# A change to a kernel

A Trainium2 kernel in raw Bass. Each change is traced through the code before it is run; then its result is given, and at the end why.

## The inputs

From the reference program:

~~~python
D_MODEL = 1024
BATCH = 1
SEQ = 512
DEPTH = 1
HEAD_DIM = 64
ATTN_HEADS = 8
ATTN_W = ATTN_HEADS * HEAD_DIM
CONV_W = 256
MEM_HEADS = 4
MEM_W = MEM_HEADS * HEAD_DIM
MIX_W = ATTN_W + CONV_W + MEM_W
N_MEM = 256
DILATED_PATTERNS = ((128, 1), (512, 4), (2048, 16))
ROPE_THETA = 500000.0
ROT_DIM = HEAD_DIM // 4
CONV_K = 31
FFN_CONV_K = 3
D_FF = 2816
IN_COLS = 3 * ATTN_W + 2 * CONV_W + MEM_W
SPLITS = (ATTN_W, 2 * ATTN_W, 3 * ATTN_W, 3 * ATTN_W + 2 * CONV_W)
NORM_EPS = 1e-6
NEG_INF = -1e30
DEPTH_2 = 2
FOX_HEADS = 8
NSA_HEADS = 8
NSA_KV_HEADS = 2
NSA_GROUP = NSA_HEADS // NSA_KV_HEADS
CMP_BLOCK = 32
CMP_STRIDE = 16
CMP_HIDDEN = 4 * HEAD_DIM
SEL_BLOCK = 64
SEL_TOPK = 16
WINDOW = 512
Q_BLOCK = 128
ROPE_DIM = HEAD_DIM // 4
D_FF_2 = 4 * D_MODEL
RMS_EPS = 1e-6
FORGET_BIAS_INIT = 3.0
FORCE_SCORE = 1e6
NEG_BIG = -1e30
FOX_W = FOX_HEADS * HEAD_DIM
NSA_W = NSA_HEADS * HEAD_DIM
KV_W = NSA_KV_HEADS * HEAD_DIM
D_IN = sum(SPLITS_2)
def setup_inputs(seed=0):
    out = dict(first_inputs(seed))
    for name, value in second_inputs(seed + 1).items():
        if name != "x":
            out[name + "_2"] = value
    return out
def setup_inputs(seed=0):
    import zlib
    import numpy as np
    out = dict(_drawn_inputs(seed))
    spreads = {}
    factors = {'mix_norm_g': 6.98,
     'mem_norm_g': 8.0,
     'q_norm_g': 8.0,
     'k_norm_g': 8.0,
     'mq_norm_g': 8.0,
     'mk_norm_g': 8.0,
     'conv_dw_b': 4.167,
     'conv_ln_g': 6.126,
     'conv_ln_b': 7.287,
     'ffn_norm_g': 3.717,
     'ffn_dw_b': 3.722,
     'norm_mix_2': 7.44,
     'b_forget_2': 5.378,
     'cmp_pos_2': 8.0,
     'cmp_b1_2': 8.0,
     'cmp_b2_2': 8.0,
     'norm_mlp_2': 3.831,
     'norm_final_2': 2.867}
    for name, (base, spread) in spreads.items():
        noise = np.random.default_rng([zlib.crc32(name.encode()), seed]).standard_normal(out[name].shape)
        drawn = base * np.exp(spread * noise) if base else spread * noise
        out[name] = __import__('jax').numpy.asarray(drawn.astype(out[name].dtype))
    for name, factor in factors.items():
        out[name] = (out[name] * factor).astype(out[name].dtype)
    return out
~~~

## The kernel

This version passes the check below. Parts that the changes do not touch are left out, as marked.

~~~python
import numpy as np
import concourse.bass as bass
from concourse import mybir
from contextlib import ExitStack
P = 128
S = 512
D = 1024
DC = D // P
HD = 64
NMEM = 256
CONV_K, CONV_W = 31, 256
HALO = CONV_K // 2
FF1, FF2 = 2816, 4096
LAYERS = 2
CMP_LEN, CMP_STEP = 32, 16
NCMP = (S - CMP_LEN) // CMP_STEP + 1
EPS = 1e-6
BIG = 1e30
TT = S // P
RING = 3
# ... lines 21 to 45 left out
def build(nc, xT, memT, positions, wstream, params, fconst, bconst, lncount, trig2, out):
# ... lines 47 to 50 left out
    with ctx:
        KIB = 1024
        base = 16512
        def at(name, shape, dtype, offset):
            return nc.alloc_sbuf_tensor_at(name, [P, *shape], dtype, offset=base + offset)
        def sem(name):
            return ctx.enter_context(nc.semaphore(name))
# ... lines 58 to 64 left out
        R = 84 * KIB
        T = R + 88 * KIB
# ... lines 67 to 69 left out
        qm = at("qm", [2, S], f32, R + 32 * KIB)
        km = at("km", [2, NMEM], f32, R + 36 * KIB)
# ... lines 72 to 84 left out
        cos1 = at("cos1", [S], f32, R + 79 * KIB)
        sin1 = at("sin1", [S], f32, R + 81 * KIB)
        mem_x = at("mem_x", [DC, NMEM], f32, R)
        mn_hi = at("mn_hi", [DC, NMEM], f32r, R + 51 * KIB)
        mn_lo = at("mn_lo", [DC, NMEM], f32r, R + 59 * KIB)
# ... lines 90 to 96 stand in the diff
        hid1_lo = at("hid1_lo", [22, S], f32r, R + 44 * KIB)
        qa = at("qa", [4, S], f32, R)
        ka = at("ka", [4, S], f32, R + 8 * KIB)
        va = at("va", [TT, 512], f32, R + 24 * KIB)
        qb = at("qb", [4, S], f32, R + 32 * KIB)
        ksw = at("ksw", [2, S], f32, R + 40 * KIB)
# ... lines 103 to 113 left out
        cprob = at("cprob", [8, 32], f32, R + 63 * KIB)
        cprobT = at("cprobT", [TT, 256], f32, R + 84 * KIB)
# ... lines 116 to 124 stand in the diff
        mx_hi, mx_lo = mx[:, :, 0, :], mx[:, :, 1, :]
        ya_hi = at("ya_hi", [4, S], f32r, R + 68 * KIB)
# ... lines 127 to 134 left out
        ri = at("ri", [S], f32, T + 6 * KIB)
        tmp = at("tmp", [3, S], f32, T + 8 * KIB)
        t1 = at("t1", [S], f32, T + 14 * KIB)
# ... lines 138 to 144 left out
        Q = T + 16 * KIB
# ... lines 146 to 151 left out
        neg_g = at("neg_g", [2], f32, Q)
# ... lines 153 to 158 left out
        ident, rot, headmean, mean1024, mean256 = (fc[:, i * P:(i + 1) * P] for i in range(5))
# ... lines 160 to 166 left out
        def pcol(name, i=0, n=1):
            a = PAR[name][0] + i
            return par[:, a:a + n]
        ps = [ctx.enter_context(nc.psum_tensor(f"bank{i}", [P, S], f32)) for i in range(8)]
        w_loaded = [sem(f"w_loaded{i}") for i in range(RING)]
        wake_set, zero_set, w_rounded, w_split, blocks_done = sem("wake_set"), sem("zero_set"), sem("w_rounded"), sem("w_split"), sem("blocks_done")
        x_loaded = [sem(f"x_loaded{n}") for n in range(4)]
        mem_loaded, par_loaded, mask_loaded, pos_loaded, lnc_loaded = (
            sem(n) for n in ("mem_loaded", "par_loaded", "mask_loaded", "pos_loaded", "lnc_loaded"))
        norm_sq, norm_sum, norm_rt, norm_hi, norm_lo = (
            sem(n) for n in ("norm_sq", "norm_sum", "norm_rt", "norm_hi", "norm_lo"))
# ... lines 178 to 191 stand in the diff
        scored, row_min, row_exp, row_sum, p_scaled, p_turned, p_kept, pv_done = (
            sem(n) for n in ("scored", "row_min", "row_exp", "row_sum", "p_scaled", "p_turned", "p_kept",
                             "pv_done"))
        conv_taps, ln_sum, ln_centred, ln_sq, ln_rt, ln_full, ln_hi, ln_lo = (
            sem(n) for n in ("conv_taps", "ln_sum", "ln_centred", "ln_sq", "ln_rt", "ln_full", "ln_hi", "ln_lo"))
        ln_ri, ln_row = sem("ln_ri"), sem("ln_row")
        o_hi, o_lo = sem("o_hi"), sem("o_lo")
# ... lines 199 to 201 left out
        fg_turned, fg_abs, fg_exp, fg_log, fg_cum, fg_parts = (
# ... lines 203 to 211 left out
        tiles, taken = [], {"act": 0, "dve": 0, "w1": 0}
# ... lines 213 to 216 left out
        def tile(kind, i, block, n, bank=None):
            who = TAKER[kind]
            taken[who] += 1
            tiles.append((kind, i, block, n, len(tiles) % 4 if bank is None else bank, who, taken[who]))
            return len(tiles) - 1
        IN1 = []
        for n, (kind, i) in enumerate(IN1_ORDER):
# ... lines 224 to 229 stand in the diff
        OUT1 = [tile("add", m, B_OUT1 + m, 1) for m in range(DC)]
        UP1 = [tile(("fg", "fu")[i % 2], i // 2, B_UP1 + i, 1) for i in range(44)]
        DN1 = [tile("add", m, B_DOWN1 + DOWN1_BLOCKS * m, DOWN1_BLOCKS) for m in range(DC)]
        HEAD2 = [("gate", 0), ("kz", 0), ("cmp", 0), ("kz", 1), ("cmp", 1), ("kz", 2), ("kz", 3)]
        TURN2 = [[("qr", i) for i in range(4)], [("kr", 0), ("kr", 1), ("v", 4), ("v", 5)],
                 [("v", i) for i in range(4)], [("cp", i) for i in range(4)]]
# ... lines 236 to 252 left out
                ph[f"down{half}"] = [tile("add", m, u + 16 + 2 * m, 2) for m in range(DC)]
            LIN.append(ph)
        def idx_of_rope(t):
            return tiles[t][1] + (4 if tiles[t][0] == "kr" else 0)
        def filled(t):
            return tiles[t][2] + tiles[t][3]
        def took(t):
            return {"act": act_took, "dve": dve_took, "w1": w1_took}[tiles[t][5]], tiles[t][6]
# ... lines 261 to 274 left out
        NORM_G = {0: "mix_g", 1: "mem_g", 2: "ffn_g", 3: "norm_mix0", 4: "norm_mlp0", 5: "norm_mix1",
# ... lines 276 to 288 left out
        def width(u):
            kind, _, t = units[u][:3]
# ... lines 291 to 302 left out
        def output(u):
            kind, h, t = units[u][:3]
            cols_ = slice(t * P, (t + 1) * P)
# ... lines 306 to 309 left out
        def group_output(u):
            _, h, t = units[u][:3]
            t2 = units[u + 2][2]
            both, row = ((ya_hi, ya_lo), h // 2) if units[u][0] == "fox" else ((yn_hi, yn_lo), h % 4)
# ... lines 314 to 330 left out
        def _(sp):
# ... lines 332 to 337 left out
            def load(slot, b, unsplit_before=False):
                if unsplit_before:
                    sp.wait_ge(blocks_done, b + (1 - RING))
                else:
                    sp.wait_ge(w_split, b + (1 - RING))
                sp.dma_start(w_raw[:, slot, :], wstream[b]).then_inc(w_loaded[slot], 16)
            for b in range(RING, SINES_AT):
                load(b % RING, b)
            sp.wait_ge(trig_packed, 1)
# ... lines 347 to 354 stand in the diff
                    load(b0 % RING, b0, unsplit_before=True)
                    b0 += 1
# ... lines 357 to 371 left out
        def _(pool):
# ... lines 373 to 394 left out
            def scale_gate(l):
                b = GATE_BLOCK[l]
                slot = b % RING
# ... lines 398 to 402 left out
                g_ = pcol(NORM_G[3 + 2 * l], 0, DC)
                nc.gpsimd.tensor_tensor(gate_weights(slot).rearrange("p (c n) -> p c n", n=32), w_, bass.AP(g_.tensor, g_.offset, [g_.ap[0], [1, DC], [0, 32]]),
                                        ALU.mult).then_inc(w_split, 1)
            for n, (b0, b1) in enumerate(RUNS):
# ... lines 407 to 412 left out
                if b1 < NBLOCKS:
                    with pool.Fori(0, 4) as turn:
                        for j in range(6):
                            slot, loads = (b1 + j) % RING, turn * 2 + ((b1 + j) // RING + 1)
# ... lines 417 to 424 left out
        def _(pe):
            last_on_bank = {}
            def linear(t, hi, lo, cols_, chunks, ready=None, first_chunk=0, last=True, base=0, part=None):
                kind, i, block_, n, bank, _, _ = tiles[t]
# ... lines 429 to 481 left out
            def linear_gate(t, n):
                _, _, block_, _, bank, _, _ = tiles[t]
# ... lines 484 to 497 left out
            def linear_w1(t, half):
                _, n, block_, _, bank, _, _ = tiles[t]
# ... lines 500 to 520 left out
            def norm_mean_half(n, part, cols_=S):
# ... lines 522 to 530 left out
                src = (sq if n != 1 else sqm)[:, last, :] if part else (acc if n != 1 else accm)[:, :]
# ... lines 532 to 548 left out
            def linear_pair(ta, tb, ready, n=None):
                for c in range(DC):
                    linear(ta, hn_hi, hn_lo, S, DC, ready, part=(c, c + 1))
                    linear(tb, hn_hi, hn_lo, S, DC, part=(c, c + 1))
                    if n is not None and c == 3:
                        norm_rows(n)
            def turn_tile(src, bank, n, rows=P):
                for t in range(n):
# ... lines 557 to 572 stand in the diff
                    _, h, t = units[u][:3]
                    w = width(u)
                    if u - u0 < 4:
                        pe.wait_ge(*freed[u - u0])
                    elif in_place(u - 4):
# ... lines 578 to 582 left out
                for u in range(i, i + n):
                    _, h, t = units[u][:3]
# ... lines 585 to 606 left out
            def values(j):
                kind, _, t = units[j][:3]
# ... lines 609 to 747 left out
            for i in range(len(IN1) + 2):
                if i < len(IN1):
                    t = IN1[i]
                    if tiles[t][0] in ("km", "vm"):
                        linear(t, mn_hi, mn_lo, NMEM, DC, (norm_lo, DC) if tiles[t][:2] == ("km", 0) else None)
# ... lines 753 to 776 left out
                if 0 <= i - 1 < len(IN1):
                    t = IN1[i - 1]
                    w = tokens(t)
                    if t in QK:
                        pe.wait_ge(qk_sq, QK[t] + 1)
                        if QK[t]:
                            pe.wait_ge(qk_ri, QK[t])
                        for c in range(w // P):
# ... lines 785 to 793 stand in the diff
                            pe.wait_ge(v_kept, TURNED[t])
                        else:
                            pe.wait_ge(norm_acc, 2 * (DC - 2))
                        turn_tile(vt1[:, TURNED[t] % 2, :], 6, w // P).then_inc(v_turned, 1)
                if 0 <= i - 2 < len(IN1) and IN1[i - 2] in QK:
                    t = IN1[i - 2]
# ... lines 800 to 811 left out
            for t in OUT1[0:2]:
                linear(t, mix_hi, mix_lo, S, DC, part=(4, DC))
# ... lines 814 to 816 left out
            for t in UP1[2:]:
# ... lines 818 to 824 stand in the diff
                on_bank = {tiles[t][4]: t for t in jobs}
# ... lines 826 to 839 stand in the diff
                        turn_tile(sq[:, v_done % 2, :], 6, TT).then_inc(v_turned, 1)
                        v_done += 1
                for i in range(len(jobs) + 2):
                    if i == 0:
                        pe.wait_ge(mask_loaded, 16)
                    if i < len(jobs) and tiles[jobs[i]][0] == "w1":
# ... lines 846 to 863 left out
                    elif i < len(jobs) - 1 and i > 2 and tiles[jobs[i - 1]][0] == "w1":
# ... lines 865 to 875 left out
                        if tiles[jobs[i - 2]][0] == "w1":
                            linear_w1(jobs[i - 2], 1)
                    if 0 <= i - 1 < len(jobs) and not (i < len(jobs) and tiles[jobs[i]][0] == "w1"):
# ... lines 879 to 888 left out
                    if i == 15:
                        pe.wait_ge(*took(ph["cmp"][1]))
                        for g in range(2):
                            for f in range(2):
                                mm = nc.tensor.matmul(ps[4][:, g * NCMP:(g + 1) * NCMP], pcol(f"w2_k{l}", f * P, P),
                                                      hidc[:, 0, f, g * NCMP:(g + 1) * NCMP], start=f == 0, stop=f == 1)
# ... lines 895 to 901 stand in the diff
                        pe.wait_ge(*took(ph["cmp"][3]))
                        pe.wait_ge(v_kept, v_done)
# ... lines 904 to 949 left out
        def _(act):
            A = nc.scalar.activation
# ... lines 952 to 1011 left out
            def exp_row(u):
                kind, w = units[u][0], width(u)
                act.wait_ge(row_min, u + 1)
                src = srow[:, u % 4, :] if kind == "b1" else s_bank(u)[:, 0:w]
                k = col_of(u)
                ins = A(exponentials(u), src, ACT.Exp, scale=-1.0, bias=cols[:, 0, k:k + 1], accum_out=cols[:, 1, k:k + 1])
                if kind not in GATED:
                    ins.then_inc(row_exp, 1)
                else:
                    ins.then_inc(row_sum, 1)
                    act.wait_ge(row_sum, sum(1 for v in units[:u + 1] if v[0] in GATED))
                    _, h, t = units[u][:3]
# ... lines 1024 to 1069 left out
            def compressed_exp(u0, t):
# ... lines 1071 to 1074 left out
                A(cprob[:, :, 0:NCMP], crow[:, 0:8 * NCMP].rearrange("p (h n) -> p h n", h=8), ACT.Exp,
                  scale=-1.0).then_inc(c_exp, 1)
# ... lines 1077 to 1082 stand in the diff
            norm_first_squares(0, x)
            act.wait_ge(mem_loaded, 16)
            norm_first(1, mem_x, mn_hi)
            norm_first_root(0)
# ... lines 1087 to 1093 stand in the diff
                        act.wait_ge(ln_centred, c + 1)
                        A(sqc[:, c, :], conv_acc[:, c, :], ACT.Square).then_inc(ln_sq, 1)
                    act.wait_ge(ln_sum, 2)
                    A(lnr[:, :], ps[3][:, 0:TT], ACT.Sqrt, bias=pcol("eps")).then_inc(ln_rt, 1)
                    exp_row(0)
                if i == len(IN1):
# ... lines 1100 to 1107 left out
                if i < len(IN1):
                    t = IN1[i]
                    kind, idx, _, _, bank = tiles[t][:5]
                    w = tokens(t)
                    if kind == "gg":
                        act.wait_ge(rs_applied, SCALED[t])
                        if idx:
                            act.wait_ge(*took(IN1[0]))
                        A(tmp[:, 2, :], ps[bank][:, :], ACT.Sigmoid).then_inc(act_took, 1)
                    elif t in QK:
                        e = QK[t]
                        act.wait_ge(blocks_done, filled(t))
# ... lines 1120 to 1136 stand in the diff
                        if TURNED[t] >= 2:
                            act.wait_ge(v_turned, TURNED[t] - 1)
                        A(vt1[:, TURNED[t] % 2, 0:w], ps[bank][:, 0:w], ACT.Copy).then_inc(act_took, 1)
                if 1 <= i:
                    t = IN1[i - 1]
                    kind, idx = tiles[t][:2]
                    w = tokens(t)
                    if t in QK:
# ... lines 1145 to 1150 stand in the diff
                        if e:
                            act.wait_ge(qk_row, e)
                        else:
                            act.wait_ge(*took(IN1[2]))
                        col = cols[:, 1, half]
                        A(tmp[:, 2, 0:w].rearrange("p (n d) -> p n d", d=HD),
                          bass.AP(col.tensor, col.offset, [col.ap[0], [1, n8], [0, HD]]), ACT.Copy).then_inc(qk_wide, 1)
                    if t in TURNED:
# ... lines 1159 to 1163 left out
                        for c in range(w // P):
                            d = v1[:, c, idx * P:(idx + 1) * P] if kind == "v" else vm[:, c, idx * P:(idx + 1) * P]
                            at_ = c if kind == "v" else TT + c
                            ins = A(d, ps[6][:, c * P:(c + 1) * P], ACT.Copy, scale=cols[:, 2, at_:at_ + 1])
# ... lines 1168 to 1175 left out
            for j in range(22 + 1):
                for k in range(2):
                    if j < 22:
# ... lines 1179 to 1183 left out
                        A(yrow[:, (2 * j + k) % 4, :], ps[tiles[t][4]][:, :], ACT.Identity, scale=pcol("ffn_w", 3 * ch + 1),
                          bias=pcol("ffn_b", ch)).then_inc(ff_lin, 1)
                    p_ = j - 1
                    if p_ >= 0 and k == 0:
                        act.wait_ge(*took(UP1[2 * p_]))
                        A(yrow[:, (2 * p_) % 4, :], yrow[:, (2 * p_) % 4, :], ACT.Silu).then_inc(ff_silu, 1)
# ... lines 1190 to 1196 stand in the diff
                act.dma_start(cs2[:, :, :], trig2).then_inc(trig2_loaded, 16)
                jobs = ph["in"]
                for i in range(len(jobs) + 1):
# ... lines 1200 to 1208 stand in the diff
                            A(ka[:, idx, :], src[:, :], ACT.Copy).then_inc(act_took, 1)
                        elif kind == "v":
                            vi = v_done + V_SEQ[idx]
                            act.wait_ge(v_turned, vi - 1)
                            A(sq[:, vi % 2, :], src[:, :], ACT.Copy).then_inc(act_took, 1)
# ... lines 1214 to 1223 stand in the diff
                            for g in range(2):
                                A(cmp_t[0:64, g, :], src[64 * g:64 * g + 64, :], ACT.Copy)
                                ins = A(cmp_t[64:128, g, 0:S - 1], src[64 * g:64 * g + 64, 1:S], ACT.Copy)
                            ins.then_inc(act_took, 1)
                    if i >= 1:
                        t = jobs[i - 1]
                        kind, idx = tiles[t][:2]
# ... lines 1231 to 1235 left out
                    if i >= 2 and tiles[jobs[i - 2]][0] == "w1" and tiles[jobs[i - 2]][1] % 2:
                        t = jobs[i - 2]
                        kv = tiles[t][1] // 2
                        act.wait_ge(blocks_done, filled(t))
                        A(w1sum[:, :], ps[7][:, kv * 256:(kv + 1) * 256], ACT.Copy).then_inc(w1_kept, 1)
                        act.wait_ge(w1_folded, 2 * l + kv + 1)
                        for f in range(2):
                            a_ = P + (2 * kv + f) * 2 * NCMP
                            A(hidc[:, kv, f, :], ps[4][:, a_:a_ + 2 * NCMP], ACT.Gelu_apprx_tanh,
                              bias=pcol(f"b1_{'kv'[kv]}{l}", f)).then_inc(w1_took, 1)
# ... lines 1246 to 1252 stand in the diff
                    act.wait_ge(mix_full, DC * l + m + 1)
                    A(mx_hi[:, m, :], tmp[:, m % 3, :], ACT.Copy, scale=0.5).then_inc(mix_rounded, 1)
                norm_ahead(4 + 2 * l, ph["out"])
                for half in range(2):
                    for i, t in enumerate(ph[f"up{half}"]):
                        n = 22 + 32 * l + 16 * half + i
                        act.wait_ge(*took(t))
# ... lines 1260 to 1271 left out
        def _(dve):
            V = nc.vector
            chain = [0]
            def link(ins):
                chain[0] += 1
                ins.then_inc(dve_chain, 1)
                dve.wait_ge(dve_chain, chain[0])
# ... lines 1279 to 1292 left out
            def scale(t):
                dve.wait_ge(blocks_done, filled(t))
                bank = ps[tiles[t][4]]
# ... lines 1296 to 1478 left out
            ang, turns, red = (angle[:, i, :] for i in range(3))
# ... lines 1480 to 1485 left out
            for c_ in (C1, C2, C3):
                link(V.scalar_tensor_tensor(out=ang, in0=turns, scalar=-c_, in1=ang, op0=ALU.mult, op1=ALU.add))
            link(V.tensor_scalar(turns, ang, np.pi / 2, None, ALU.add))
            link(V.tensor_scalar(red, turns, PI, -TWO_PI, ALU.is_gt, ALU.mult))
# ... lines 1490 to 1495 stand in the diff
            for i in range(len(IN1) + 2):
                if i == 4:
                    for c in range(1, DC - 1):
                        norm_add(1, c, NMEM)
                if i == 6:
                    dve.wait_ge(trig_ready, 128)
# ... lines 1502 to 1512 left out
                if i < len(IN1) and tiles[IN1[i]][0] == "gg":
# ... lines 1514 to 1518 left out
                    dve.wait_ge(*took(IN1[i]))
                    dve.wait_ge(rs_applied, SCALED[IN1[i]])
                    V.tensor_tensor(conv_in[:, c, HALO:HALO + S], ps[tiles[IN1[i - 1]][4]][:, :], tmp[:, 2, :],
                                    ALU.mult).then_inc(dve_took, 1)
                if 0 <= i - 1 < len(IN1) and IN1[i - 1] in QK:
# ... lines 1524 to 1538 stand in the diff
                    dve.wait_ge(qk_sum, e + 1)
                    if e >= 2:
                        dve.wait_ge(qk_wide, e - 1)
                    var, tall = ps[4][:, 16:16 + n8], ps[4][:, 32:32 + n8]
                    V.tensor_tensor(var.rearrange("p (t h) -> p t h", h=2), ps[4][:, 0:n8].rearrange("p (t h) -> p t h", h=2),
                                    bass.AP(extra.tensor, extra.offset, [extra.ap[0], [1, n8 // 2], [0, 2]]),
                                    ALU.add).then_inc(qk_var, 1)
# ... lines 1546 to 1551 left out
                    V.scalar_tensor_tensor(out=cols[:, 1, half], in0=tall, scalar=1.5, in1=cols[:, 1, half],
                                           op0=ALU.add, op1=ALU.mult).then_inc(qk_ri, 1)
                if 0 <= i - 2 < len(IN1) and IN1[i - 2] in QK:
                    t = IN1[i - 2]
                    kind, idx = tiles[t][:2]
# ... lines 1557 to 1577 stand in the diff
                V.tensor_tensor(mix_lo[:, 4 + c, :], lny[:, c, :], mix_hi[:, 4 + c, :].bitcast(f32),
                                ALU.subtract).then_inc(ln_lo, 1)
# ... lines 1580 to 1582 left out
            for j in range(22 + 1):
                for k in range(2):
# ... lines 1585 to 1592 left out
                    if p_ >= 0 and k == 1:
                        dve.wait_ge(ff_full, p_ + 1)
                        dve.wait_ge(ff_hi, p_ + 1)
                        V.tensor_tensor(hid1_lo[:, p_, :], tmp[:, p_ % 3, :], hid1_hi[:, p_, :].bitcast(f32),
                                        ALU.subtract).then_inc(ff_lo, 1)
                    if j < 22:
                        t = UP1[2 * j + k]
                        ch, y, src = j + 22 * k, yrow[:, (2 * j + k) % 4, :], ps[tiles[t][4]]
                        dve.wait_ge(ff_lin, 2 * j + k + 1)
                        link(V.scalar_tensor_tensor(out=y[:, 1:S], in0=src[:, 0:S - 1], scalar=pcol("ffn_w", 3 * ch),
                                                    in1=y[:, 1:S], op0=ALU.mult, op1=ALU.add))
# ... lines 1604 to 1646 stand in the diff
                        dve.wait_ge(cmp_out, 2 * l + 2)
                        a_ = PAR[f"b2_v{l}"][0]
                        for r in range(4):
                            ins = V.tensor_tensor(vbd[32 * r:32 * r + NCMP, :, r * HD:(r + 1) * HD],
                                                  ps[6][0:NCMP, 0:P].rearrange("p (g d) -> p g d", g=2),
                                                  par[0:NCMP, a_:a_ + P].rearrange("p (g d) -> p g d", g=2), ALU.add)
# ... lines 1653 to 1655 left out
                    if i < len(jobs) and tiles[jobs[i]][0] == "cp":
# ... lines 1657 to 1667 left out
                    if i < len(jobs) and tiles[jobs[i]][0] == "cmp":
                        kv = tiles[jobs[i]][1]
                        dve.wait_ge(*took(jobs[i]))
                        for g in range(2):
                            src = cmp_t[:, g, 0:1]
                            src = bass.AP(src.tensor, src.offset, [src.ap[0], [2, 16], [CMP_STEP, NCMP]])
# ... lines 1674 to 1676 left out
                            ins = V.tensor_tensor(d, src, pv, ALU.add)
# ... lines 1678 to 1701 left out
                    if i == 8:
# ... lines 1703 to 1705 left out
                        link(V.tensor_tensor(rt[0:8, :], cum, c3[0:8, :], ALU.subtract))
                        link(V.tensor_copy(mid_b[0:8, :], rt[0:8, :]))
                        V.tensor_copy(c3[32:40, :], mid_b[0:8, :])
# ... lines 1709 to 1715 stand in the diff
                        dve.wait_ge(cmp_rot, l + 1)
                        for g in range(2):
                            cs_ = [csc[:, n, 0:NCMP] for n in range(2)]
                            sl = slice(g * NCMP, (g + 1) * NCMP)
                            link(V.tensor_tensor(tmp[:, 0, sl], t1[:, sl], cs_[0], ALU.mult))
                            link(V.tensor_tensor(tmp[:, 1, sl], ps[5][:, sl], cs_[1], ALU.mult))
                            rows = slice(64 * g, 64 * g + 64)
                            ins = V.tensor_tensor(kc[rows, g, :], tmp[rows, 0, sl], tmp[rows, 1, sl], ALU.add)
# ... lines 1724 to 1771 left out
def _stream(i):
    w, kvm = i["w_in"][0], i["w_mem_kv"][0]
    glu = w[:, 1536:2048].reshape(D, 2, 2, P).transpose(0, 2, 1, 3).reshape(D, 512)
    at = {"ga": (glu, 0, 256), "gg": (glu, 128, 256), "q": (w, 0, P), "k": (w, 512, P), "v": (w, 1024, P),
          "qm": (w, 2048, P), "km": (kvm, 0, P), "vm": (kvm, 256, P)}
    out = []
    for kind, n in IN1_ORDER:
# ... lines 1779 to 1783 left out
    for l in range(LAYERS):
# ... lines 1785 to 1792 left out
        w1 = [a.reshape(4, 4, P, 256).transpose(0, 2, 1, 3).reshape(4, P, 1024) for a in i["cmp_w1_2"][l]]
        w1 = [w1[0][:2], w1[0][2:], w1[1][:2], w1[1][2:]]
# ... lines 1795 to 1799 left out
        out.append(np.stack([_blocks(ga), _blocks(gb)], axis=1).reshape(-1, P, 1024))
# ... lines 1801 to 1805 left out
    return np.ascontiguousarray(np.concatenate(out, axis=0))
# ... lines 1807 to 1810 left out
        at, w = PAR[name]
# ... lines 1812 to 1845 left out
def _inv_freq():
    f = np.float32
    return np.power(f(500000.0), -np.arange(0, 16, 2, dtype=f) / f(16)).astype(f)
def _constants():
    f = np.float32
    p = np.arange(P)
    rot = np.zeros((P, P), f)
# ... lines 1853 to 1859 stand in the diff
    valid0 = np.zeros((P, 32), f)
    valid0[:, :NCMP] = end[None, :] <= p[:, None]
    n = np.arange(64)
    both = ((p[:, None] % 64 == n[None, :]) & (n[None, :] < 2 * NCMP)).astype(f)
    parts = (p[:, None] % 32 == np.arange(32)[None, :]).astype(f)
# ... lines 1865 to 1872 left out
        for part in (0, 32, 64):
# ... lines 1874 to 1877 left out
    count = (gap <= 64).astype(int) + ((gap % 4 == 0) & (gap <= 256)) + ((gap % 16 == 0) & (gap <= 1024))
    lnc = np.where(count > 0, -np.log(np.maximum(count, 1)), BIG).astype(f)
    lnc = lnc.reshape(TT, P, S).transpose(1, 0, 2)
    inv = np.zeros((P, 1), f)
# ... lines 1882 to 1888 stand in the diff
    from concourse.bass_utils import run_bass_kernel_spmd
    i = {k: np.asarray(v) for k, v in inputs.items()}
    fconst, bconst, lnc, trig2 = _constants()
# ... lines 1892 to 1904 left out
~~~

## The check

Each version is built for the chip and then run in the instruction-level simulator with its race detector on. The run must end, and the outputs must be finite and agree with the reference within bounds. A version can fail by a data race, a semaphore race, a deadlock, NaN or inf, wrong values, a read of memory that it has not written, or a refusal by the build. The simulator fills memory that was never written with NaN and refuses most reads of bytes that still belong to an earlier tile.

## Change 1, to the kernel above

~~~diff
--- before.py
+++ after.py
@@ -90,7 +90,7 @@
         angle = at("angle", [3, 32], f32, R + 32 * KIB)
         pos_i = at("pos_i", [32], dt.int32, R + 33 * KIB)
         pos_f = at("pos_f", [32], f32, R + 34 * KIB)
-        trig = at("trig", [2, 32], f32, R + 35 * KIB)
+        trig = at("trig", [3, 32], f32, R + 35 * KIB)
         mix_hi = at("mix_hi", [DC, S], f32r, R)
         mix_lo = at("mix_lo", [DC, S], f32r, R + 16 * KIB)
         hid1_hi = at("hid1_hi", [22, S], f32r, R)
@@ -116,9 +116,8 @@
         cmp_t = at("cmp_t", [2, S], f32, R + 66 * KIB)
         cmp_g = at("cmp_g", [2, 16, 64], f32, R + 70 * KIB)
         w1sum = at("w1sum", [256], f32, R + 62 * KIB)
-        rope_hi = at("rope_hi", [2, S], f32r, R + 16 * KIB)
-        rope_lo = at("rope_lo", [2, S], f32r, R + 20 * KIB)
-        rot_r = at("rot_r", [P], f32r, R + 64 * KIB)
+        rope_v = at("rope_v", [2, S], f32, R + 16 * KIB)
+        rope_w = at("rope_w", [2, S], f32, R + 20 * KIB)
         cs2 = at("cs2", [2, S], f32, R + 82 * KIB)
         sg = at("sg", [2 * DC, S], f32, R)
         mx = at("mx", [DC, 2, S], f32r, R)
@@ -178,14 +177,13 @@
         par_early, fc_loaded, norm_cols = sem("par_early"), sem("fc_loaded"), sem("norm_cols")
         norm_acc, norm_ri, norm_row = sem("norm_acc"), sem("norm_ri"), sem("norm_row")
         csc_kept, trig_scaled = sem("csc_kept"), sem("trig_scaled")
-        rope_split, rot_rounded = sem("rope_split"), sem("rot_rounded")
+        rope_moved = sem("rope_moved")
         rs_kept, rs_applied, rope_in, gated = sem("rs_kept"), sem("rs_applied"), sem("rope_in"), sem("gated")
         act_took, dve_took, dve_chain, act_chain = (
             sem(n) for n in ("act_took", "dve_took", "dve_chain", "act_chain"))
-        qk_sq, qk_sum, qk_var, qk_rt, qk_ri, qk_wide, qk_row, qk_raw, qk_final, rope_sum = (
-            sem(n) for n in ("qk_sq", "qk_sum", "qk_var", "qk_rt", "qk_ri", "qk_wide", "qk_row", "qk_raw", "qk_final",
-                             "rope_sum"))
-        rotated, roped, v_turned, v_kept = sem("rotated"), sem("roped"), sem("v_turned"), sem("v_kept")
+        qk_sq, qk_sum, qk_var, qk_rt, qk_ri, qk_wide, qk_row, qk_raw, qk_final = (
+            sem(n) for n in ("qk_sq", "qk_sum", "qk_var", "qk_rt", "qk_ri", "qk_wide", "qk_row", "qk_raw", "qk_final"))
+        v_turned, v_kept = sem("v_turned"), sem("v_kept")
         trig_angle, trig_filled, trig_packed, trig_ready = (
             sem(n) for n in ("trig_angle", "trig_filled", "trig_packed", "trig_ready"))
         norm_gx, w1_took, w1_kept, w1_folded = sem("norm_gx"), sem("w1_took"), sem("w1_kept"), sem("w1_folded")
@@ -224,6 +222,8 @@
             IN1.append(tile(kind, i, B_IN1 + n, 1, n if n < 4 else (n - 4) % 3))
         QK = {t: e for e, t in enumerate(t for t in IN1 if tiles[t][0] in ("q", "k", "qm", "km"))}
         ROPE = {t: n for n, t in enumerate(t for t in IN1 if tiles[t][0] in ("q", "k"))}
+        RAW = {t: n for n, t in enumerate(t for t in IN1 if tiles[t][0] in ("qm", "km"))}
+        SWAPPED = ((0, 8), (8, 0), (64, 72), (72, 64))
         TURNED = {t: n for n, t in enumerate(t for t in IN1 if tiles[t][0] in ("v", "vm"))}
         def tokens(t):
             return NMEM if tiles[t][0] in ("km", "vm") else S
@@ -347,8 +347,9 @@
             sp.wait_ge(trig_filled, 2)
             for n, full in enumerate((sin1, cos1)):
                 for row in (0, 8, 64, 72):
+                    part = 2 if n == 0 and row in (8, 72) else n
                     sp.dma_start(full[row:row + 8, :].rearrange("f (a j) -> f a j", a=16),
-                                 trig[:, n, :]).then_inc(trig_ready, 16)
+                                 trig[:, part, :]).then_inc(trig_ready, 16)
             for n, (b0, b1) in enumerate(RUNS):
                 b0 = max(b0, SINES_AT)
                 if n:
@@ -557,16 +558,6 @@
                     mm = nc.tensor.transpose(ps[bank][:, t * rows:(t + 1) * rows], src[0:rows, t * P:(t + 1) * P],
                                              ident[0:rows, 0:rows])
                 return mm
-            def rotate(n, src, cols_=S):
-                if 0 < n <= len(ROPE):
-                    pe.wait_ge(rope_sum, n)
-                elif n:
-                    pe.wait_ge(roped, n - len(ROPE))
-                nc.tensor.matmul(ps[5][:, 0:cols_], rot, src, start=True, stop=True).then_inc(rotated, 1)
-            def rotate_split(n, slot):
-                pe.wait_ge(roped, n - len(ROPE))
-                nc.tensor.matmul(ps[5][:, :], rot_r[:, :], rope_hi[:, slot, :], start=True, stop=False)
-                nc.tensor.matmul(ps[5][:, :], rot_r[:, :], rope_lo[:, slot, :], start=False, stop=True).then_inc(rotated, 1)
             def scores(i, u0, freed, n=2):
                 kind = units[i][0]
                 for u in range(i, i + n):
@@ -785,9 +776,6 @@
                             mm = nc.tensor.matmul(ps[4][:, 2 * c:2 * c + 2], sq[:, QK[t] % 2, c * P:(c + 1) * P],
                                                   headmean[:, 0:P:HD], start=True, stop=True)
                         mm.then_inc(qk_sum, 1)
-                    if t in ROPE:
-                        pe.wait_ge(qk_raw, QK[t] + 1)
-                        rotate(ROPE[t], tmp[:, ROPE[t] % 2, :])
                     if t in TURNED:
                         pe.wait_ge(*took(t))
                         if TURNED[t]:
@@ -818,7 +806,7 @@
                 linear(t, hn_hi, hn_lo, S, DC)
             for n, t in enumerate(DN1):
                 linear(t, hid1_hi, hid1_lo, S, 22, (ff_lo, 0) if n == 0 else None)
-            roped_n, v_done = len(ROPE), len(TURNED)
+            v_done = len(TURNED)
             for l in range(LAYERS):
                 ph = LIN[l]
                 jobs = ph["in"]
@@ -826,14 +814,9 @@
                 spare = (w1_kept, 2 * l + 2)
                 first_free = [spare if b == 7 else took(on_bank[b]) for b in ((2, 7, 0, 1) if l == 0 else (0, 1, 2, 7))]
                 def finish(m):
-                    nonlocal roped_n, v_done
+                    nonlocal v_done
                     t = jobs[m]
                     kind = tiles[t][0]
-                    if kind in ("qr", "kr"):
-                        pe.wait_ge(rot_rounded, l + 1)
-                        pe.wait_ge(rope_split, 6 * l + idx_of_rope(t) + 1)
-                        rotate_split(roped_n, roped_n % 2)
-                        roped_n += 1
                     if kind == "v":
                         pe.wait_ge(*took(t))
                         pe.wait_ge(v_kept, v_done)
@@ -895,7 +878,6 @@
                         mm.then_inc(cmp_out, 1)
                     if i == 18:
                         pe.wait_ge(cmp_biased, l + 1)
-                        pe.wait_ge(roped, roped_n - len(ROPE))
                         nc.tensor.matmul(ps[5][:, 0:2 * NCMP], rot, t1[:, 0:2 * NCMP], start=True,
                                          stop=True).then_inc(cmp_rot, 1)
                     if i == 25:
@@ -1077,6 +1059,10 @@
             def compressed_keep(u0, t):
                 act.wait_ge(c_turned, TT * LIN_OF[u0] + t + 1)
                 A(cprobT[:, t, :], ps[3][:, 0:256], ACT.Copy).then_inc(c_kept, 1)
+            def move_rows(n, src):
+                act.wait_ge(rope_in, n + 1)
+                for to, at_ in SWAPPED:
+                    act.dma_start(rope_w[to:to + 8, n % 2, :], src[at_:at_ + 8, :]).then_inc(rope_moved, 16)
             norm_first(0, x, hn_hi)
             act.dma_start(pos_i[:, :], positions).then_inc(pos_loaded, 16)
             act.dma_start(par[:, EARLY:], params[:, EARLY:]).then_inc(par_loaded, 16)
@@ -1087,7 +1073,8 @@
             act.wait_ge(norm_row, 1)
             A(rs[:, :], ps[7][:, :], ACT.Copy).then_inc(rs_kept, 1)
             act.wait_ge(trig_angle, 1)
-            A(trig[:, :, :], angle[:, 0:2, :], ACT.Sin).then_inc(trig_packed, 1)
+            A(trig[:, 0:2, :], angle[:, 0:2, :], ACT.Sin)
+            A(trig[:, 2, :], angle[:, 0, :], ACT.Sin, scale=-1.0).then_inc(trig_packed, 1)
             for i in range(len(IN1) + 1):
                 if i == len(IN1) - 1:
                     for c in range(2):
@@ -1120,17 +1107,12 @@
                         if e >= 2:
                             act.wait_ge(qk_sum, e - 1)
                         A(sq[:, e % 2, 0:w], ps[bank][:, 0:w], ACT.Square).then_inc(qk_sq, 1)
-                        if t in ROPE:
-                            if ROPE[t] >= 2:
-                                act.wait_ge(rotated, ROPE[t] - 1)
-                            A(tmp[:, ROPE[t] % 2, :], ps[bank][:, :], ACT.Identity,
-                              scale=neg_g[:, 0:1] if kind == "q" else pcol("k_g")).then_inc(qk_raw, 1)
-                        elif kind == "qm":
+                        if kind == "qm":
                             A(qm[:, idx, :], ps[bank][:, :], ACT.Identity, scale=neg_g[:, 1:2]).then_inc(qk_raw, 1)
-                        else:
+                        elif kind == "km":
                             A(km[:, idx, :], ps[bank][:, 0:w], ACT.Identity, scale=pcol("mk_g")).then_inc(qk_raw, 1)
-                        if t not in ROPE:
-                            act.wait_ge(qk_raw, e + 1)
+                        if t in RAW:
+                            act.wait_ge(qk_raw, RAW[t] + 1)
                             act.sem_inc(act_took, 1)
                     elif t in TURNED:
                         act.wait_ge(blocks_done, filled(t))
@@ -1145,6 +1127,8 @@
                         e, n8 = QK[t], 2 * w // P
                         q_like = kind in ("q", "qm")
                         half = slice(8 * (e % 2), 8 * (e % 2) + n8)
+                        if t in ROPE:
+                            move_rows(ROPE[t], tmp[:, ROPE[t] % 2, :])
                         act.wait_ge(qk_var, e + 1)
                         A(cols[:, 1, half], ps[4][:, 16:16 + n8], ACT.Sqrt, scale=64.0 if q_like else 1.0).then_inc(qk_rt, 1)
                         act.wait_ge(qk_ri, e + 1)
@@ -1190,7 +1174,7 @@
                     if p_ >= 0 and k == 1:
                         act.wait_ge(ff_full, p_ + 1)
                         A(hid1_hi[:, p_, :], tmp[:, p_ % 3, :], ACT.Copy).then_inc(ff_hi, 1)
-            roped_n, v_done = 8, 6
+            v_done = 6
             for l in range(LAYERS):
                 ph = LIN[l]
                 norm_ahead(3 + 2 * l, LIN[0]["down1"] if l else DN1)
@@ -1200,9 +1184,7 @@
                     if i < len(jobs):
                         t = jobs[i]
                         kind, idx, _, _, bank = tiles[t][:5]
-                        if kind in ("qr", "kr"):
-                            act.wait_ge(blocks_done, filled(t))
-                        elif kind not in ("cp", "w1"):
+                        if kind not in ("cp", "w1", "qr", "kr"):
                             act.wait_ge(rs_applied, SCALED[t])
                         src = ps[bank]
                         if kind == "kz":
@@ -1214,10 +1196,8 @@
                         elif kind == "gate":
                             A(fgs[:, :], src[:, :], ACT.Identity, bias=pcol(f"fgate_b{l}")).then_inc(act_took, 1)
                         elif kind in ("qr", "kr"):
-                            rn = roped_n + idx + (4 if kind == "kr" else 0)
-                            act.wait_ge(roped, max(rn - 1 - len(ROPE), 0))
-                            A(rope_hi[:, rn % 2, :], src[:, :], ACT.Copy,
-                              scale=-0.125 if kind == "qr" else 1.0).then_inc(rope_in, 1)
+                            n = len(ROPE) + 6 * l + idx_of_rope(t)
+                            move_rows(n, rope_v[:, n % 2, :])
                         elif kind == "cmp":
                             if idx:
                                 act.wait_ge(cmp_full, 2 * l + 1)
@@ -1246,7 +1226,6 @@
                     if i == 3:
                         act.wait_ge(fg_abs, l + 1)
                         A(z32[:, 2, :, :], z32[:, 1, :, :], ACT.Exp, scale=-1.0).then_inc(fg_exp, 1)
-                roped_n += 6
                 v_done += 6
                 attend(FIRST["fox", l], FIRST["nsa", l], ph["gates"])
                 for m in range(DC):
@@ -1490,6 +1469,7 @@
             link(V.tensor_tensor(turns, turns, red, ALU.add))
             link(V.tensor_scalar(turns, turns, PI, -PI, ALU.min, ALU.max))
             V.tensor_scalar(ang, ang, PI, -PI, ALU.min, ALU.max).then_inc(trig_angle, 1)
+            V.memset(rope_w[:, :, :], 0.0)
             V.memset(conv_in[:, :, 0:HALO], 0.0)
             V.memset(conv_in[:, :, HALO + S:], 0.0)
             dve.wait_ge(rs_kept, 1)
@@ -1524,15 +1504,12 @@
                     t = IN1[i - 1]
                     kind, idx, _, _, bank = tiles[t][:5]
                     if t in ROPE:
-                        n = ROPE[t]
-                        part = (t1, ri)[n % 2]
-                        dve.wait_ge(rotated, n + 1)
-                        V.scalar_tensor_tensor(out=part[:, :], in0=ps[bank][:, :],
-                                               scalar=neg_g[:, 0:1] if kind == "q" else pcol("k_g"), in1=cos1[:, :],
-                                               op0=ALU.mult, op1=ALU.mult).then_inc(dve_took, 1)
-                        link(V.tensor_tensor(ps[5][:, :], ps[5][:, :], sin1[:, :], ALU.mult))
-                        dve.wait_ge(*took(t))
-                        V.tensor_tensor(part[:, :], ps[5][:, :], part[:, :], ALU.add).then_inc(rope_sum, 1)
+                        g_ = neg_g[:, 0:1] if kind == "q" else pcol("k_g")
+                        dve.wait_ge(qk_sq, QK[t] + 1)
+                        V.scalar_tensor_tensor(out=tmp[:, ROPE[t] % 2, :], in0=ps[bank][:, :], scalar=g_, in1=sin1[:, :],
+                                               op0=ALU.mult, op1=ALU.mult).then_inc(rope_in, 1)
+                        link(V.scalar_tensor_tensor(out=ps[bank][:, :], in0=ps[bank][:, :], scalar=g_, in1=cos1[:, :],
+                                                    op0=ALU.mult, op1=ALU.mult))
                     e, n8 = QK[t], 2 * tokens(t) // P
                     half = slice(8 * (e % 2), 8 * (e % 2) + n8)
                     extra = cols[:, 3, TT:TT + 2] if kind == "km" else cols[:, 3, 0:TT]
@@ -1557,21 +1534,24 @@
                     e, w = QK[t], tokens(t)
                     dve.wait_ge(qk_row, e + 1)
                     if t in ROPE:
-                        n = ROPE[t]
-                        part = (t1, ri)[n % 2]
-                        dve.wait_ge(rope_sum, n + 1)
+                        part = (t1, ri)[ROPE[t] % 2]
+                        dve.wait_ge(*took(t))
                         if kind == "q":
                             V.tensor_tensor(q1[:, idx, :], ps[7][:, :], part[:, :], ALU.mult).then_inc(qk_final, 1)
                         else:
                             V.tensor_tensor(k1[:, idx, :], ps[7][:, :], part[:, :], ALU.mult).then_inc(qk_final, 1)
                     elif kind == "qm":
-                        dve.wait_ge(qk_raw, e + 1)
+                        dve.wait_ge(qk_raw, RAW[t] + 1)
                         V.tensor_tensor(qm[:, idx, :], ps[7][:, :], qm[:, idx, :], ALU.mult).then_inc(qk_final, 1)
                     else:
-                        dve.wait_ge(qk_raw, e + 1)
+                        dve.wait_ge(qk_raw, RAW[t] + 1)
                         V.tensor_tensor(km[:, idx, :], ps[7][:, 0:w], km[:, idx, :], ALU.mult).then_inc(qk_final, 1)
                 for _ in range(IN1_TAPS.get(i, 0)):
                     conv_tap()
+                if 0 <= i - 1 < len(IN1) and IN1[i - 1] in ROPE:
+                    n, bank = ROPE[IN1[i - 1]], tiles[IN1[i - 1]][4]
+                    dve.wait_ge(rope_moved, 64 * (n + 1))
+                    V.tensor_tensor((t1, ri)[n % 2][:, :], ps[bank][:, :], rope_w[:, n % 2, :], ALU.add).then_inc(dve_took, 1)
             attend_first(len(U1))
             for c in range(2):
                 dve.wait_ge(ln_hi, c + 1)
@@ -1604,43 +1584,37 @@
                         V.scalar_tensor_tensor(out=y[:, 0:S - 1], in0=src[:, 1:S], scalar=pcol("ffn_w", 3 * ch + 2),
                                                in1=y[:, 0:S - 1], op0=ALU.mult, op1=ALU.add).then_inc(dve_took, 1)
             add_residual(DN1, 3)
-            roped_n = len(ROPE)
             for l in range(LAYERS):
                 ph = LIN[l]
                 dve.wait_ge(blocks_done, B_L + l * LAYER_BLOCKS)
                 V.memset(kc[:, :, :], 0.0)
                 V.memset(vbd[:, :, :], 0.0)
                 V.memset(cmp_g[:, :, :, 2 * NCMP:], 0.0)
-                V.tensor_copy(rot_r[:, :], rot).then_inc(rot_rounded, 1)
+                V.memset(rope_w[:, :, :], 0.0)
                 link(V.memset(c3[:, :], 0.0))
                 norm_factor(3 + 2 * l)
                 jobs = ph["in"]
                 dve.wait_ge(rs_kept, 3 + 2 * l)
                 for i in range(len(jobs) + 2):
-                    if 0 <= i - 2 < len(jobs) and tiles[jobs[i - 2]][0] in ("qr", "kr"):
-                        t = jobs[i - 2]
-                        kind, idx, _, _, bank = tiles[t][:5]
-                        dve.wait_ge(fg_parts, l + 1)
+                    if i < len(jobs) and tiles[jobs[i]][0] in ("qr", "kr"):
+                        kind, _, _, _, bank = tiles[jobs[i]][:5]
+                        n = len(ROPE) + 6 * l + idx_of_rope(jobs[i])
                         dve.wait_ge(trig_scaled, 2 * (l + 1))
-                        dve.wait_ge(roped, roped_n - len(ROPE))
-                        dve.wait_ge(rotated, roped_n + 1)
-                        V.scalar_tensor_tensor(out=t1[:, :], in0=ps[bank][:, :], scalar=-0.125 if kind == "qr" else 1.0,
-                                               in1=cs2[:, 0, :], op0=ALU.mult, op1=ALU.mult).then_inc(dve_took, 1)
-                        link(V.tensor_tensor(ps[5][:, :], ps[5][:, :], cs2[:, 1, :], ALU.mult))
-                        dve.wait_ge(*took(t))
-                        if kind == "qr":
-                            V.tensor_tensor(qb[:, idx, :], ps[5][:, :], t1[:, :], ALU.add).then_inc(roped, 1)
-                        else:
-                            V.tensor_tensor(ksw[:, idx, :], ps[5][:, :], t1[:, :], ALU.add).then_inc(roped, 1)
-                        roped_n += 1
-                    if i < len(jobs) and tiles[jobs[i]][0] in ("qr", "kr"):
-                        kind, idx, _, _, bank = tiles[jobs[i]][:5]
-                        n = 6 * l + idx_of_rope(jobs[i])
-                        dve.wait_ge(rope_in, n + 1)
-                        V.scalar_tensor_tensor(out=rope_lo[:, n % 2, :], in0=ps[bank][:, :],
-                                               scalar=-0.125 if kind == "qr" else 1.0,
-                                               in1=rope_hi[:, n % 2, :].bitcast(f32), op0=ALU.mult,
-                                               op1=ALU.subtract).then_inc(rope_split, 1)
+                        dve.wait_ge(blocks_done, filled(jobs[i]))
+                        for m, out_ in ((1, rope_v[:, n % 2, :]), (0, ps[bank][:, :])):
+                            ins = V.scalar_tensor_tensor(out=out_, in0=ps[bank][:, :],
+                                                         scalar=-0.125 if kind == "qr" else 1.0, in1=cs2[:, m, :],
+                                                         op0=ALU.mult, op1=ALU.mult)
+                            if m:
+                                ins.then_inc(rope_in, 1)
+                            else:
+                                link(ins)
+                    if 0 <= i - 1 < len(jobs) and tiles[jobs[i - 1]][0] in ("qr", "kr"):
+                        kind, idx, _, _, bank = tiles[jobs[i - 1]][:5]
+                        n = len(ROPE) + 6 * l + idx_of_rope(jobs[i - 1])
+                        dve.wait_ge(rope_moved, 64 * (n + 1))
+                        V.tensor_tensor((qb if kind == "qr" else ksw)[:, idx, :], ps[bank][:, :], rope_w[:, n % 2, :],
+                                        ALU.add).then_inc(dve_took, 1)
                     if i < len(jobs) and jobs[i] in SCALED:
                         scale(jobs[i])
                     if i == 26:
@@ -1709,7 +1683,6 @@
                         link(V.tensor_tensor(t1[0:8, :], rt[0:8, :], mid_b[0:8, :], ALU.subtract))
                         V.tensor_copy(c3[64:72, :], t1[0:8, :]).then_inc(fg_parts, 1)
                     if i == 17:
-                        dve.wait_ge(roped, roped_n - len(ROPE))
                         dve.wait_ge(cmp_out, 2 * l + 1)
                         V.tensor_scalar(t1[:, 0:62], ps[4][:, 0:62], pcol(f"b2_k{l}"), None, ALU.add).then_inc(cmp_biased, 1)
                     if i == 19:
@@ -1853,7 +1826,7 @@
     for h in (0, 64):
         for d in range(8):
             rot[h + d + 8, h + d] = -1.0
-            rot[h + d, h + d + 8] = 1.0
+            rot[h + d, h + d + 8] = -1.0
     headmean = (p[:, None] // HD == p[None, :] // HD).astype(f) / HD
     tri = (np.arange(S)[None, :] >= p[:, None]).astype(f)
     end = np.arange(NCMP) * CMP_STEP + CMP_LEN - 1
@@ -1882,7 +1855,8 @@
     for h in (0, 64):
         inv[h:h + 8, 0] = inv[h + 8:h + 16, 0] = _inv_freq()
     ang = (i[None, :].astype(f) * inv).astype(f)
-    trig2 = np.stack([np.cos(ang), np.sin(ang)], axis=1).astype(f)
+    sign = np.where(p % 64 // 8 == 1, f(-1), f(1))
+    trig2 = np.stack([np.cos(ang), sign[:, None] * np.sin(ang)], axis=1).astype(f)
     return fconst, bconst, np.ascontiguousarray(lnc), np.ascontiguousarray(trig2)
 def kernel(**inputs):
     import concourse.bacc as bacc
~~~

### Trace

1. Hunks in order.
- `trig` grows from 256 to 384 bytes at R+35 KiB.
- `rope_v` and `rope_w` (4 KiB each, R+16 and R+20 KiB) replace `rope_hi`/`rope_lo`; `rot_r` goes.
- `rope_moved` replaces `rope_split`/`rot_rounded`; `rope_sum`, `rotated` and `roped` go. `RAW` and `SWAPPED` appear.
- SP picks `trig[:, 2, :]` for rows 8 and 72 of `sin1`.
- PE loses `rotate`, `rotate_split` and the `roped` wait before `cmp_rot`; bank 5 loses its rope use.
- ACT gains `move_rows` (four DMAs) and a negative sine, and `qk_raw` is counted by `RAW`.
- DVE multiplies by sine into `tmp` or `rope_v`, multiplies by cosine in place in PSUM, waits for `rope_moved` and adds. It also zeroes `rope_w`.
- `rot` changes sign in columns 8..15 and `trig2` in rows 8..15 of each head.

2. Signs. `SWAPPED` holds (to, from) = (0,8), (8,0), (64,72), (72,64). Row 0 receives source row 8, which was multiplied by `sin1` row 8, filled from `A(trig[:, 2, :], angle[:, 0, :], ACT.Sin, scale=-1.0)`. That gives -x[8]·sin. Row 8 receives row 0 times plain sine, +x[0]·sin. The old `rot` gave the same pair. The gain is applied to the source row, as when `tmp` was scaled before the rotation. The angle is clamped to [-PI, PI], so its negation stays in that range.

3. Does the compressed key rotation keep its sign? `rot[h + d, h + d + 8] = -1.0` gives -src[d] in row 8. It is multiplied by `csc[:, 1]`, negative in row 8 if it is sampled from `trig2`. The product is +src[d]·sin. The filling of `csc` is left out, but this pair of edits is consistent with that source.

4. `trig`: are all three parts written before the SP reads? ACT issues two Sin activations, and `trig_packed` is on the second. ACT is strict FIFO, so the first is finished too. The region ends at R+35 KiB+384 bytes, still inside the old `qm` overlap. `trig_ready` remains eight DMAs, 128.

5. First layer, tile n=0. DVE waits `qk_sq`, so ACT has finished squaring the bank. It writes `tmp[:, 0, :]` with `rope_in` = 1, then writes cosine times the bank into the same bank, linked. Each instruction has one PSUM tensor input and writes fp32, which is legal. ACT waits `rope_in` 1 and issues four DMAs, 16 each. At the end of the same DVE iteration `rope_moved` must reach 64. For n=1, `rope_in` becomes 2 only in a later iteration, after that wait; then 128. For n=7 the wait is 512. No two moves are in flight together in this phase, so each threshold has exactly one set of increments. `tmp` slot n%2 is reused after the move was seen.

6. Rows 16..63 of `rope_w` come from `V.memset(rope_w[:, :, :], 0.0)`, placed before the first `rope_in` on DVE. No NaN reaches the add. Buffers declared in the omitted lines at R+20 KiB cannot be checked; the printed `mix_lo` rows there are written later by attention.

7. `qk_raw` for the unroped tiles: ACT increments for `qm` and `km`, then waits `RAW[t] + 1`; DVE waits the same number. The counts match. The `dve_took` increment of a roped tile moves to the end of iteration i, still after any `gg` increment at i, as before. No reorder of takers appears.

8. Later layers, memset of `rope_w`: it stands after `dve.wait_ge(blocks_done, B_L + l * LAYER_BLOCKS)`, so matmuls over `hid1_hi` or the previous layer's buffers are done. The zeroing is ordered.

9. Later layers, the moves. The DVE body at iteration i does first, for `jobs[i]`, `ins.then_inc(rope_in, 1)`, and only afterwards, for `jobs[i - 1]`, `dve.wait_ge(rope_moved, 64 * (n + 1))`. Take l=0, `qr` 0 at iteration i, n=8, and `qr` 1 at i+1, n=9. At i: `rope_in` = 9. ACT issues four DMAs from `rope_v` slot 0. At i+1: DVE waits `blocks_done`, multiplies, sets `rope_in` = 10, and then waits `rope_moved` >= 576. `rope_moved` held 512 after the first layer.

10. Can ACT start the n=9 moves before the n=8 moves land? Its gate is `act.wait_ge(rope_in, n + 1)` = 10, met before DVE has waited for 576. Printed ACT code between the two jobs contains no wait on `rope_moved`. So eight DMAs may be in flight on one semaphore, total 640. The threshold 576 needs 64 of those 128 increments, and any of them count.

11. Does queue order rescue this? Both sets are issued by ACT. The Trainium skill's DMA page says completion is not FIFO per issuing engine, and warns that two in-flight DMAs sharing a semaphore can let the wait for the earlier pass early. These copies have 8 partitions, so k divides 8: at most 8 engines carry data, and the sequencer posts the other 8 or more increments of each DMA immediately. Four n=9 DMAs can add at least 32 at once, while n=8 copies are still landing. DVE would then read `rope_w[:, 0, :]` unfinished.

12. Are two rope jobs really adjacent? The assembly of `jobs` is left out. `TURN2` lists `[("qr", i) for i in range(4)]` as one group and `kr` 0, 1 side by side; only four `w1` tiles exist to fall between groups. The slot choice `n % 2` also expects two in flight. Adjacency is very likely, though not printed.

13. Slot reuse in the same place: n=10 writes `rope_v` slot 0 after the 576 wait at the previous iteration, so it rests on the same weak wait. The final sum into `qb` and `ksw` does too.

14. Remaining places. Bank 5 at i == 18: only the compressed rotation uses it among the printed rope parts, so dropping the `roped` wait costs nothing. `t1` is no longer written by rope in the later layers. A deadlock check: ACT at a `qr` job waits on DVE's first block of that iteration, which needs `blocks_done` and `trig_scaled`; no printed wait there closes a cycle.

15. Weighing: signs, fills and first-layer counts hold. The fault is the shared `rope_moved` in the later layers, where increments of move n+1 can meet the wait for move n. It is a matter of ordering, so a race detector should report it before values matter. The remaining doubt is whether the simulator treats DMAs of one queue as ordered, and the omitted job order. The forecast is a semaphore race.

Verdict before the run: it fails with a semaphore race (chance of passing: 35 in 100).

### Result

The version failed with a semaphore race.

~~~text
SemaphoreRace: DVE (I-16571) waits for semaphore $130 rope_moved >= 576, which can be met by Activation (I-13347) (incremented it to 528), Activation (I-13348) (incremented it to 544), Activation (I-13349) (incremented it to 560), Activation (I-13350) (incremented it to 576) and also by Activation (I-13349) (incremented it to 560), Activation (I-13350) (incremented it to 576), Activation (I-13352) (incremented it to 592), Activation (I-13353) (incremented it to 608): on hardware the wait may pass after either.
~~~

## Trying a fix

Steps 9 to 11 found it. The wait for 576 is move n=8's: I-13347 to I-13350 raise `rope_moved` from 512 to 576, while I-13352 and I-13353, very likely move n=9's, can stand in. Each parity of `n` needs its own semaphore, like its slot.

~~~diff
--- before.py
+++ after.py
@@ -178,5 +178,5 @@
         norm_acc, norm_ri, norm_row = sem("norm_acc"), sem("norm_ri"), sem("norm_row")
         csc_kept, trig_scaled = sem("csc_kept"), sem("trig_scaled")
-        rope_moved = sem("rope_moved")
+        rope_moved = [sem(f"rope_moved{n}") for n in range(2)]
         rs_kept, rs_applied, rope_in, gated = sem("rs_kept"), sem("rs_applied"), sem("rope_in"), sem("gated")
         act_took, dve_took, dve_chain, act_chain = (
@@ -1063,5 +1063,5 @@
                 act.wait_ge(rope_in, n + 1)
                 for to, at_ in SWAPPED:
-                    act.dma_start(rope_w[to:to + 8, n % 2, :], src[at_:at_ + 8, :]).then_inc(rope_moved, 16)
+                    act.dma_start(rope_w[to:to + 8, n % 2, :], src[at_:at_ + 8, :]).then_inc(rope_moved[n % 2], 16)
             norm_first(0, x, hn_hi)
             act.dma_start(pos_i[:, :], positions).then_inc(pos_loaded, 16)
@@ -1551,5 +1551,5 @@
                 if 0 <= i - 1 < len(IN1) and IN1[i - 1] in ROPE:
                     n, bank = ROPE[IN1[i - 1]], tiles[IN1[i - 1]][4]
-                    dve.wait_ge(rope_moved, 64 * (n + 1))
+                    dve.wait_ge(rope_moved[n % 2], 64 * (n // 2 + 1))
                     V.tensor_tensor((t1, ri)[n % 2][:, :], ps[bank][:, :], rope_w[:, n % 2, :], ALU.add).then_inc(dve_took, 1)
             attend_first(len(U1))
@@ -1613,5 +1613,5 @@
                         kind, idx, _, _, bank = tiles[jobs[i - 1]][:5]
                         n = len(ROPE) + 6 * l + idx_of_rope(jobs[i - 1])
-                        dve.wait_ge(rope_moved, 64 * (n + 1))
+                        dve.wait_ge(rope_moved[n % 2], 64 * (n // 2 + 1))
                         V.tensor_tensor((qb if kind == "qr" else ksw)[:, idx, :], ps[bank][:, :], rope_w[:, n % 2, :],
                                         ALU.add).then_inc(dve_took, 1)
~~~

Move n+2 is the next on move n's semaphore. It starts only after its `rope_in`, which DVE raises after its wait for move n, so its increments are ordered after that wait. Moves up to n of one parity number n // 2 + 1, at 64 each: n=8 waits for 320. One more semaphore is allocated, fewer than the change removed. The main doubt is a fault hidden behind this one, such as `rope_w` overlapping a left-out buffer in the first layer. Chance of passing: 77 in 100.

The patched version passed the check.

The run confirms that a semaphore for each parity of `n` ends the race, with all counts met and values within bounds; the patched version was not run on a chip. The patch cures the fault and gives up nothing: moves n and n+1 may still be in flight together. The overlap of `rope_w` with a left-out buffer, which the forecast feared, did not show. In the first layer the old wait was already sound, so that hunk only follows the new counting.

## Why change 1 failed

An increment that a wait did not count must be ordered after the wait or after the counted increments; move n+1's were neither. The Trainium skill's DMA page gives the reason: one issuing engine's DMAs need not complete in order, so two in flight that share a semaphore can let the wait for the earlier pass early. Before the change the rotation was a TensorE matmul, and matmuls complete in program order.

A chip would be harmed. With 8 partitions k is 8, so each DMA posts 8 at once; eight DMAs post 64, enough for the wait before any data lands. DVE could add stale `rope_w` rows (not run).

The trace in hindsight. The forecast of the trace was right, and by the true cause; steps 9 to 11 decided it, and their numbers hold when recounted. Step 11 stopped at "at least 32 at once" from n=9; the n=8 set posts another 32, and together these already meet 576.

Step 12 rested on the left-out assembly of `jobs`; the message bears out two sets in flight together. Step 15's doubt is settled for the checker: it does not treat DMAs issued by ACT as completing in order. Step 3 on `csc` and the deadlock check in step 14 rested partly on left-out lines; the patched version keeps those parts and passed. Step 13's reuse of the `rope_v` slot rested on the same weak wait, and is sound with the new one.

To carry over. When a change adds DMAs that count on one semaphore, check whether the consumer releases the next set before it waits for the current one. If so, wait before the next set is released, or give each in-flight slot its own semaphore and check that the increments of a slot's next set are ordered after its last wait or after the increments that this wait counted.
